# A change to a kernel

A Trainium2 kernel in raw Bass. Each change is traced through the code before it is run; then its result is given, and at the end why.

## The inputs

From the reference program:

~~~python
D_MODEL = 1024
BATCH = 1
SEQ = 512
DEPTH = 2
EPS = 1e-6
D_FF = 2816
GLA_HEADS = 4
GLA_DK = 128
GLA_DV = 256
GLA_GATE_RANK = 16
GLA_GATE_TAU = 16.0
GLA_CHUNK = 64
GLA_QK = GLA_HEADS * GLA_DK
GLA_V = GLA_HEADS * GLA_DV
SSD_HEADS = 16
SSD_HEADDIM = 64
SSD_STATE = 128
SSD_GROUPS = 2
SSD_CONV = 4
SSD_CHUNK = 128
SSD_INNER = SSD_HEADS * SSD_HEADDIM
SSD_BC = SSD_GROUPS * SSD_STATE
SSD_CONV_CH = SSD_INNER + 2 * SSD_BC
HY_IN_SIZES = (GLA_QK, GLA_QK, GLA_V, GLA_V, GLA_GATE_RANK, SSD_INNER, SSD_CONV_CH, SSD_HEADS)
HY_IN_WIDTH = 2 * GLA_QK + 2 * GLA_V + GLA_GATE_RANK + SSD_INNER + SSD_CONV_CH + SSD_HEADS
MIX_WIDTH = GLA_V + SSD_INNER
DSA_HEADS = 16
DSA_Q_RANK = 256
DSA_LATENT = 128
DSA_VDIM = 64
IDX_HEADS = 16
IDX_DIM = 64
TOPK_MAX = 256
Q_BLOCK = 128
REL_BUCKETS = 32
REL_MAX_DIST = 128
kernel_name = 'hybrid_gla_ssd_dsa_macaron'
~~~

The reference program's inputs, by name, type and shape:

~~~text
x: float32 [1, 512, 1024]
ffn_norm_g: float32 [2, 2, 1024]
ffn_w_gate: float32 [2, 2, 1024, 2816]
ffn_w_up: float32 [2, 2, 1024, 2816]
ffn_w_down: float32 [2, 2, 2816, 1024]
mix_norm_g: float32 [2, 1024]
hy_w_in: float32 [1, 1024, 5664]
gla_w_gate2: float32 [1, 16, 512]
gla_b_gate: float32 [1, 512]
gla_norm_g: float32 [1, 1024]
ssd_conv_w: float32 [1, 4, 1536]
ssd_conv_b: float32 [1, 1536]
ssd_dt_bias: float32 [1, 16]
ssd_a_log: float32 [1, 16]
ssd_d: float32 [1, 16]
ssd_norm_g: float32 [1, 1024]
hy_w_out: float32 [1, 2048, 1024]
dsa_w_dq: float32 [1, 1024, 256]
dsa_q_norm_g: float32 [1, 256]
dsa_w_uq: float32 [1, 256, 2048]
dsa_w_dkv: float32 [1, 1024, 128]
dsa_kv_norm_g: float32 [1, 128]
dsa_w_uv: float32 [1, 16, 128, 64]
dsa_w_o: float32 [1, 1024, 1024]
idx_w_q: float32 [1, 256, 1024]
idx_w_k: float32 [1, 1024, 64]
idx_ln_g: float32 [1, 64]
idx_ln_b: float32 [1, 64]
idx_w_w: float32 [1, 1024, 16]
rel_bias: float32 [32, 16]
final_norm_g: float32 [1024]
~~~

## The kernel

This version passes the check below. Parts that the changes do not touch are left out, as marked.

~~~python
from contextlib import ExitStack
import concourse.bass as bass
from concourse import mybir
F32 = mybir.dt.float32
F32R = mybir.dt.float32r
I32 = mybir.dt.int32
I8 = mybir.dt.int8
ALU = mybir.AluOpType
ACT = mybir.ActivationFunctionType
KB = 1024
P = 128
TOK = 512
D = 1024
KT = D // P
TT = TOK // P
# ... lines 16 to 18 left out
GH, GDK, GDV, GRANK, GTAU = 4, 128, 256, 16, 16.0
# ... lines 20 to 30 left out
LEVELS = 7
AH, AL, AV, AQR = 16, 128, 64, 256
# ... lines 33 to 39 left out
SLOTS = 4
UC = KT * P
PHASES = ((0, 8), (8, 8), (16, 6))
STAGES = ["ffn0", "mix0", "ffn1", "ffn2", "mix1", "ffn3"]
def build_program(nc, a, out):
    ctx = ExitStack()
    with ctx:
        def sb(name, shape, dt=F32):
            return ctx.enter_context(nc.sbuf_tensor(name, shape, dt))
        def sem(name):
            return ctx.enter_context(nc.semaphore(name))
        x = sb("x", [P, KT, TOK])
        H0 = nc.sbuf_base
# ... lines 53 to 57 left out
        ident = sb("ident", [P, P])
        ones = sb("ones", [P, P])
        sq = sb("sq", [P, 4, TOK])
        rs = sb("rs", [P, 4, 16])
        rms_rows = sb("rms_rows", [P, TOK])
        gains = sb("gains", [P, 176])
        pcols = sb("pcols", [P, 16])
        ps = ctx.enter_context(nc.psum_tensor("ps", [P, 8, 512], F32))
# ... lines 66 to 68 left out
        def at(name, shape, kb, dt=F32):
            return nc.alloc_sbuf_tensor_at(name, shape, dt, offset=A0 + int(kb * KB))
        act_hi = at("act_hi", [P, 8, TOK], 0, F32R)
        act_lo = at("act_lo", [P, 8, TOK], 16, F32R)
        silu_gate = at("silu_gate", [P, 2, TOK], 32)
        prod = at("prod", [P, 2, TOK], 36)
        x_in = at("x_in", [P, TT, D], 40)
# ... lines 76 to 83 stand in the diff
        o_hi = at("o_hi", [P, KT, TOK], 0, F32R)
        o_lo = at("o_lo", [P, KT, TOK], 16, F32R)
        gla_sums = at("gla_sums", [P, GH, TOK], 32)
        gla_level = at("gla_level", [P, 2, GH, TOK], 40)
        gla_attn = at("gla_attn", [P, TT, GH, P], 56)
# ... lines 89 to 91 left out
        masks = at("masks", [P, LEVELS + 1, P], 98, I8)
        tri = at("tri", [P, P], 99)
        gla_state = gla_level[:, 0, 0:2, :].rearrange("p a b -> p (a b)").rearrange("p (h v) -> p h v", h=GH)
# ... lines 95 to 148 left out
        UB, XB, un, xn = {}, {}, 0, KT
        for st in STAGES:
# ... lines 151 to 154 left out
        OPS, NORMS, XNORM = {}, {}, {}
        for st in STAGES:
# ... lines 157 to 167 left out
        for st, z in NORMS.items():
# ... lines 169 to 175 left out
        GROUP_BANKS = (2, 6, 4)
# ... lines 177 to 179 left out
        GAIN = {st: KT * int(st[3]) if st.startswith("ffn") else 32 + KT * int(st[3]) for st in STAGES}
# ... lines 181 to 186 left out
        for n in range(NUNITS):
            acc[n % SLOTS] += 16 * parts[n]
            LAND.append(acc[n % SLOTS])
# ... lines 190 to 196 stand in the diff
        x_upd = sem("x_upd")
        s_tap0, e_hi, e_lo = sem("s_tap0"), sem("e_hi"), sem("e_lo")
        y_gated = sem("y_gated")
# ... lines 200 to 202 left out
        r_silu, z_silu, z_out = sem("r_silu"), sem("z_silu"), sem("z_out")
        wg2_landed = sem("wg2_landed")
        silu_done, mul_done, ahi_done, alo_done = sem("silu_done"), sem("mul_done"), sem("ahi_done"), sem("alo_done")
# ... lines 206 to 213 stand in the diff
        g_zero, v_half_mm, v_half_out = sem("g_zero"), sem("v_half_mm"), sem("v_half_out")
        g_dec, g_decm, g_kt, g_kev, g_o, g_oev, g_st, g_S = (sem(n) for n in (
            "g_dec", "g_decm", "g_kt", "g_kev", "g_o", "g_oev", "g_st", "g_S"))
# ... lines 217 to 225 left out
        d_raw, d_kx, d_cen, d_kc, d_sq, d_ss, d_rs, d_bc = (sem("d_" + n) for n in ("raw", "index_k_raw", "cen", "index_k_centred", "sq", "ss", "rs", "bc"))
# ... lines 227 to 231 left out
        k_top, k_mask, k_causal = sem("k_top"), sem("k_mask"), sem("k_causal")
        R0, X0, V_ORDER = 9, 17, (1, 2, 3, 0)
# ... lines 234 to 240 stand in the diff
            def load(n, i, srcs):
                if n >= SLOTS or not isinstance(i, int):
                    sp.wait_ge(lo_ready, n - SLOTS + 1 + 4 * i)
                for dst, src in srcs:
                    sp.dma_start(dst, src).then_inc(raw_landed[n % SLOTS], 16)
# ... lines 246 to 249 left out
            def columns(n, w, c0, tiles, kt=KT):
                with sp.Fori(0, tiles // 4) as i:
# ... lines 252 to 254 left out
            with nc.allow_non_contiguous_dma(reason="a few hundred parameters, one number each"):
                x_rows = a["x"][0].rearrange("(t p) d -> p t d", p=P)
                sp.dma_start(prow[0:32, 0, :], a["ffn_norm_g"].rearrange("l a (k p) -> (l a k) p", p=P)).then_inc(ffn_gain_landed, 16)
                sp.dma_start(x_in[:, :, 0:D // 2], x_rows[:, :, 0:D // 2]).then_inc(x_landed[0], 16)
                first_gate, first_up = (kp(w[0, 0])[:, :, 0:P] for w in (wg, wu))
                sp.dma_start(slot(0), first_gate).then_inc(raw_landed[0], 16)
                sp.dma_start(x_in[:, :, D // 2:D], x_rows[:, :, D // 2:D]).then_inc(x_landed[1], 16)
                sp.dma_start(slot(1), first_up).then_inc(raw_landed[1], 16)
            def row_params():
                rows = [(0, 32, a["mix_norm_g"].rearrange("l (k p) -> (l k) p", p=P), 16),
                        (0, GB_B, a["gla_b_gate"].rearrange("l (k p) -> (l k) p", p=P), 4),
                        (0, GB_N, a["gla_norm_g"].rearrange("l (k p) -> (l k) p", p=P), 8),
                        (0, GB_CB, a["ssd_conv_b"].rearrange("l (k p) -> (l k) p", p=P), 12),
# ... lines 268 to 273 stand in the diff
            def column_params():
                dv = a["ssd_d"].rearrange("l (t two) -> (l two) t", two=2)
                for h in range(2):
                    sp.dma_start(pcols[h * 64:(h + 1) * 64, 0:8], dv[h:h + 1, :].to_broadcast([64, 8])).then_inc(cols_landed, 16)
                sp.dma_start(pcols[DT0:DT0 + SH, 8:9], a["ssd_dt_bias"].rearrange("l h -> h l")).then_inc(cols_landed, 16)
                sp.dma_start(pcols[DT0:DT0 + SH, 9:10], a["ssd_a_log"].rearrange("l h -> h l")).then_inc(cols_landed, 16)
                sp.dma_start(pcols[0:IDIM, 11:12], a["idx_ln_g"].rearrange("l h -> h l")).then_inc(cols_landed, 16)
                sp.dma_start(pcols[0:IDIM, 12:13], a["idx_ln_b"].rearrange("l h -> h l")).then_inc(cols_landed, 16)
                sp.dma_start(rel_bias_sb[:, :], a["rel_bias"]).then_inc(l_landed, 16)
                sp.dma_start(bucket_sb[:, :], a["bucket_onehot"]).then_inc(l_landed, 16)
            for st in STAGES:
                n = UB[st]
                if st.startswith("ffn"):
                    q = int(st[3])
                    g_src, u_src, d_src = (kp(w[q // 2, q % 2]) for w in (wg, wu, wd))
                    for f0, nf in PHASES:
                        first = n == 0
# ... lines 291 to 317 left out
                else:
# ... lines 319 to 324 left out
                    for j in range(2):
                        load(n + 4 + j, 0, [(slot(n + 4 + j, 2, 512), kp(a["idx_w_q"][0])[:, :, j * 512:(j + 1) * 512])])
# ... lines 327 to 339 stand in the diff
            pool.memset(ident[:, :], 0.0).then_inc(consts_ready, 1)
            pool.iota(ij[:, 0, :], pattern=[[1, P]], base=0, channel_multiplier=0).then_inc(iota_ready, 1)
            pool.iota(ij[:, 1, :], pattern=[[0, P]], base=0, channel_multiplier=1).then_inc(iota_ready, 1)
            pool.wait_ge(consts_ready, 2)
            pool.affine_select(out=ident[:, :], in_=ident[:, :], compare_op=ALU.not_equal, fill=1.0,
                               base=0, pattern=[[-1, P]], channel_multiplier=1).then_inc(consts_ready, 1)
            pool.wait_ge(l_ev, 2)
            pool.wait_ge(x_upd, 2 * KT)
            pool.dma_start(line_dram, line[:, :].rearrange("h (o c) -> h o c", o=1).to_broadcast([AH, SKEW, LINE])).then_inc(l_scr, 16)
            if "mix0" in STAGES:
                pool.wait_ge(x_upd, XB["mix0"])
# ... lines 351 to 355 left out
                pool.wait_ge(x_upd, XB["mix0"] + KT)
# ... lines 357 to 363 left out
            if "mix1" in STAGES:
                pool.wait_ge(x_upd, XB["ffn1"] if "mix0" in STAGES else KT)
# ... lines 366 to 384 left out
        def _(act):
            def produce_hi(n, i=0):
                if n >= NUNITS:
                    return
                s = n % SLOTS
                act.wait_ge(raw_landed[s], LAND[n] + 16 * i)
                if n >= SLOTS:
                    act.wait_ge(unit_used, n - SLOTS + 1 + 4 * i)
                act.activation(w_hi[:, s, :], w_raw[:, s, :], ACT.Copy).then_inc(hi_ready, 1)
            def next_x(st, xc, m):
                act.wait_ge(x_upd, xc + m + 1)
                if st in GAIN:
                    act.activation(h_hi[:, m, :], x[:, m, :], ACT.Copy,
                                   scale=gains[:, GAIN[st] + m:GAIN[st] + m + 1]).then_inc(ohi_done, 1)
# ... lines 399 to 404 stand in the diff
                return act.activation(squared_x[:, t, :], x_in[:, t, :], ACT.Square, accum_out=rs[:, 3, t:t + 1])
            def line_out():
                act.wait_ge(l_mm, 1)
# ... lines 408 to 414 stand in the diff
                act.activation(rms_rows[:, :], ps[:, SPREAD_BANK(st), :], ACT.Copy).then_inc(rb_ready, 1)
            def operand_hi(e, dst, between):
                for d in range(KT):
                    between(d)
                    act.wait_ge(omul_done, GATED[e] + d + 1)
                    act.activation(dst[:, d, :], sq[:, d % 4, :], ACT.Copy).then_inc(ohi_done, 1)
            def ffn(st, nxt):
# ... lines 422 to 448 left out
            def mix0(nxt):
                n = UB["mix0"]
                act.wait_ge(cols_landed, 16 * 6)
                produce_hi(n + SLOTS)
                rms_out("mix0")
                for t in range(1, 4):
                    produce_hi(n + t + SLOTS)
                act.wait_ge(g_gate_b, GH)
                g0, g1 = gla_level[:, 0, :, :], gla_level[:, 1, :, :]
                act.activation(g0, g1, ACT.Abs).then_inc(g_abs, 1)
                act.wait_ge(g_abs, 1)
# ... lines 460 to 467 stand in the diff
                    act.activation(gla_gate[:, v, :], gla_gate[:, v, :], ACT.Silu).then_inc(r_silu, 1)
                for s in range(8):
                    if s % 4 == 3:
                        for i, c in enumerate(V_ORDER):
                            if i < TT - 1:
                                act.wait_ge(v_half_mm, (TT - 1) * (s // 4) + i + 1)
                            else:
                                act.wait_ge(unit_used, n + 9 + s + 1)
# ... lines 476 to 484 stand in the diff
                               scale=1.0 / GTAU).then_inc(g_dec, 1)
                act.wait_ge(g_decm, 1)
                act.activation(gla_level[:, 1, :, :], gla_level[:, 1, :, :], ACT.Exp, scale=1.0 / GTAU).then_inc(g_dec, 1)
# ... lines 488 to 493 left out
                act.activation(dt_tmp[R, 0, :], dt_tmp[R, 0, :], ACT.Exp, scale=-1.0).then_inc(s_dt, 1)
                act.wait_ge(s_dt, 2)
                act.activation(dt_tmp[R, 0, :], dt_tmp[R, 0, :], ACT.Ln, bias=1.0).then_inc(s_dt, 1)
                act.activation(pcols[R, 10:11], pcols[R, 9:10], ACT.Exp).then_inc(s_dt, 1)
                for c in range(TT):
                    act.wait_ge(g_o, c + 1)
                    for b in range(2):
                        act.activation(gla_vT[:, 4 * b:4 * b + 4, c * P:(c + 1) * P],
                                       ps[:, 2 + b, :].rearrange("p (m t) -> p m t", m=4), ACT.Copy).then_inc(g_oev, 1)
                    if c < TT - 1:
                        r_gate(3 + c)
                for m in range(GVT):
                    if m == 0:
                        act.wait_ge(g_oev, 2 * TT)
                    act.activation(osq[:, m // 2, m % 2, :], gla_vT[:, m, :], ACT.Square).then_inc(sq_ready, 1)
# ... lines 509 to 515 left out
                def conv_silu(m):
                    act.wait_ge(s_conved, m + 1)
                    act.activation(xbc[:, m, :], sq[:, m % 2, :], ACT.Silu).then_inc(s_silu, 1)
                def decays(c):
                    acum_chunk, wt = acum_rows[:, c % 2, :, :], wtok[:, c % 2, :, :]
                    act.wait_ge(s_D, c + 1)
                    act.activation(ssd_attn[:, c % 2, :, :], ssd_attn[:, c % 2, :, :], ACT.Exp).then_inc(s_pexp, 1)
                    act.wait_ge(s_wd, c + 1)
                    act.activation(wt[:, 0, :], wt[:, 0, :], ACT.Exp).then_inc(s_w, 1)
                    act.activation(wt[:, 1, :], acum_chunk[:, :, P - 1], ACT.Exp).then_inc(s_ea, 1)
                    act.wait_ge(s_ea, 2 * c + 1)
                    act.activation(acum_chunk, acum_chunk, ACT.Exp).then_inc(s_ea, 1)
# ... lines 528 to 530 left out
                for m in range(XT):
                    produce_hi(n0 + m + SLOTS)
                    act.wait_ge(tile_out, 4 + X0 + m + 1)
                    if m >= 2:
                        act.wait_ge(s_silu, m - 1)
                    act.activation(sq[:, m % 2, :], conv_in[:, m % 2, 0:TOK], ACT.Identity, scale=gains[:, GB_CW + m:GB_CW + m + 1],
                                   bias=gains[:, GB_CB + m:GB_CB + m + 1]).then_inc(s_tap0, 1)
# ... lines 538 to 567 left out
            def mix1(nxt):
# ... lines 569 to 583 left out
                def q_out(t):
# ... lines 585 to 589 left out
                    act.activation(dst, ps[:, 4 + (T1 + t) % 4, :], ACT.Copy,
                                   scale=1.0 if t < KT else float(AL) ** -0.5).then_inc(tile_out, 1)
# ... lines 592 to 614 left out
                def values_out(k):
                    b, half = k // 2, k % 2
                    act.wait_ge(a_pv, 4 * k + 4)
                    act.activation(att_out[:, 4 * half:4 * half + 4, b * P:(b + 1) * P],
                                   ps[:, 6 + half, :].rearrange("p (m t) -> p m t", m=4), ACT.Copy).then_inc(a_o, 1)
                act.wait_ge(d_acc, (TT - 1) * IH)
                for r in range(NR + LAG + 4):
# ... lines 622 to 635 left out
                    if EARLY <= r < EARLY + KT:
                        d = r - EARLY
                        act.wait_ge(a_o, 2 * (TT - 1))
                        act.activation(o_hi[:, d, 0:TOK - P], att_out[:, d, 0:TOK - P], ACT.Copy).then_inc(e_hi, 1)
                for d in range(KT):
                    if d % 4 == 0:
                        act.wait_ge(a_o, 2 * TT - 1 + d // 4)
                    act.activation(o_hi[:, d, TOK - P:TOK], att_out[:, d, TOK - P:TOK], ACT.Copy).then_inc(ohi_done, 1)
# ... lines 644 to 650 left out
            act.activation(gains[:, 0:32], ps[:, 0, 0:32], ACT.Copy).then_inc(gains_ready, 1)
            act.wait_ge(gains_ready, 1)
            for m in range(KT):
                act.wait_ge(xt_done, m + 1)
                act.activation(h_hi[:, m, :], ps[:, 2 + m % 6, :], ACT.Copy, scale=gains[:, m:m + 1]).then_inc(ohi_done, 1)
                if m in (0, 3):
                    produce_hi(m // 3)
# ... lines 658 to 660 left out
            squares(3).then_inc(ss_done, 1)
            produce_hi(2)
            produce_hi(3)
            for k, st in enumerate(STAGES):
                nxt = (STAGES + ["final"])[k + 1]
                if st.startswith("ffn"):
                    ffn(st, nxt)
                elif st == "mix0":
# ... lines 669 to 674 stand in the diff
                if n >= NUNITS:
                    return
                s = n % SLOTS
                dve.wait_ge(hi_ready, n + 1 + 4 * i)
                dve.tensor_tensor(w_lo[:, s, :], w_raw[:, s, :], w_hi[:, s, :].bitcast(F32),
                                  ALU.subtract).then_inc(lo_ready, 1)
# ... lines 681 to 685 left out
            def newton(val, y, t):
                step(dve.tensor_scalar(t.bitcast(I32), val.bitcast(I32), 1, None, ALU.logical_shift_right))
                step(dve.tensor_scalar(y.bitcast(I32), t.bitcast(I32), -1.0, float(0x5f3759df), ALU.mult, ALU.add))
                for r in range(3):
                    step(dve.scalar_tensor_tensor(out=t, in0=y, scalar=-0.5, in1=y, op0=ALU.mult, op1=ALU.mult))
                    step(dve.tensor_tensor(t, t, val, ALU.mult))
                    last = dve.scalar_tensor_tensor(out=y, in0=t, scalar=1.5, in1=y, op0=ALU.add, op1=ALU.mult)
# ... lines 693 to 704 stand in the diff
                if st in GAIN:
                    dve.wait_ge(ohi_done, OPS[st] + m + 1)
                    dve.scalar_tensor_tensor(out=h_lo[:, m, :], in0=x[:, m, :], scalar=gains[:, GAIN[st] + m:GAIN[st] + m + 1],
                                             in1=h_hi[:, m, :].bitcast(F32), op0=ALU.mult, op1=ALU.subtract).then_inc(opnd_ready, 1)
            def add_square(st, m):
                if m:
                    dve.wait_ge(sq_ready, KT * NORMS[st] + m + 1)
                    if m > 1:
                        dve.wait_ge(sq_added, (KT - 1) * XNORM[st] + m - 1)
                    dve.tensor_tensor(sq[:, 3, :], sq[:, 3, :], sq[:, m % 2, :], ALU.add).then_inc(sq_added, 1)
            def add_groups(xc, n, m):
                if m == 0:
                    dve.wait_ge(grp_ready, 1)
                else:
                    dve.wait_ge(x_upd, xc + m)
# ... lines 720 to 722 left out
                dve.wait_ge(grp_steps, 3 * m + 2)
                dve.tensor_tensor(xgrp[:, 0, :], xgrp[:, 0, :], xgrp[:, 1, :], ALU.add).then_inc(grp_steps, 1)
                dve.wait_ge(grp_steps, 3 * m + 3)
# ... lines 726 to 740 stand in the diff
                rsqrt(NORMS[nxt], TT, 1.0 / D, SUM_BANK(nxt))
            def operand(z, o, src, bank, hi, lo, gated):
                dve.wait_ge(bc_done, z + 1)
                def low(d):
                    dve.wait_ge(ohi_done, o + d + 1)
                    dve.tensor_tensor(lo[:, d, :], sq[:, d % 4, :], hi[:, d, :].bitcast(F32),
                                      ALU.subtract).then_inc(opnd_ready, 1)
                for d in range(KT):
# ... lines 749 to 752 left out
                    dve.tensor_tensor(sq[:, d % 4, :], src[:, d, :], ps[:, bank(d), :], ALU.mult).then_inc(omul_done, 1)
# ... lines 754 to 756 left out
            def add_x(xc, n, i, j, scale, bank=None):
                dve.wait_ge(unit_used, n + 1 + j + 4 * i)
                dve.wait_ge(x_upd, xc)
                xt = x[:, bass.ds(4 * i + j, 1), :] if not isinstance(i, int) else x[:, 4 * i + j:4 * i + j + 1, :]
                b = 4 + j if bank is None else bank
                dve.scalar_tensor_tensor(out=xt, in0=ps[:, b:b + 1, :], scalar=scale, in1=xt,
                                         op0=ALU.mult, op1=ALU.add).then_inc(x_upd, 1)
            def ffn(st, nxt):
# ... lines 765 to 767 left out
                for ph, (f0, nf) in enumerate(PHASES):
                    f = fb + f0
                    def pair(i):
                        for j in range(2):
                            produce_lo(n + 2 * j + SLOTS, i)
                            if ph == 0 and j == 0 and isinstance(i, int):
                                dve.wait_ge(rb_ready, XNORM[st] + 1)
# ... lines 775 to 803 left out
            def mix0(nxt):
                n = UB["mix0"]
                dve.wait_ge(cols_landed, 16 * 6)
                dve.wait_ge(gains_ready, 3)
                def tile(t, dst, scale=None):
                    u = n + t + (8 if t >= R0 else 0) + (KT if t >= X0 else 0)
                    dve.wait_ge(unit_used, u + 1)
                    src = ps[0:dst.shape[0], 4 + t % 4, :]
                    if scale is None:
                        dve.tensor_tensor(dst, src, rms_rows[0:dst.shape[0], :], ALU.mult).then_inc(tile_out, 1)
                    else:
                        dve.scalar_tensor_tensor(out=dst, in0=src, scalar=scale, in1=rms_rows[:, :], op0=ALU.mult,
                                                 op1=ALU.mult).then_inc(tile_out, 1)
                R = slice(DT0, DT0 + SH)
                produce_lo(n + SLOTS)
                dve.wait_ge(rb_ready, XNORM["mix0"] + 1)
                dve.wait_ge(unit_used, n + 1)
                dve.tensor_tensor(sq[0:GRANK, 0, :], ps[0:GRANK, 4, :], rms_rows[0:GRANK, :], ALU.mult).then_inc(g_glr, 1)
                dve.tensor_tensor(small[R, :], ps[R, 4, :], rms_rows[R, :], ALU.mult).then_inc(tile_out, 1)
                def gate_sums():
                    g1 = gla_level[:, 1, :, :]
                    dve.wait_ge(g_abs, 3)
                    dve.scalar_tensor_tensor(out=g1, in0=g1, scalar=0.0, in1=gla_level[:, 0, :, :], op0=ALU.min,
                                             op1=ALU.subtract).then_inc(g_scan, 1)
                    dve.wait_ge(g_scan, 1)
                    for h in range(GH):
# ... lines 830 to 846 stand in the diff
                    s = 1 << (LEVELS - 1 - l)
                    b4, m4 = level(gla_sums[:, :, :], s), level(gla_level[:, l % 2, :, :], s)
                    ref = b4[:, :, 0, s - 1:s].to_broadcast([P, GH * TOK // (2 * s), s])
                    if l >= 2:
# ... lines 851 to 856 stand in the diff
                    dve.wait_ge(g_exp, l + 1)
                    dve.tensor_tensor(m4[:, :, 0, :], m4[:, :, 0, :], level(gla_k[:, :, :], s)[:, :, 0, :], ALU.mult).then_inc(g_mul, 1)
                    dve.tensor_tensor(m4[:, :, 1, :], m4[:, :, 1, :], level(gla_q[:, :, :], s)[:, :, 1, :], ALU.mult).then_inc(g_mul, 1)
                def masked(l):
                    for c in range(TT):
# ... lines 862 to 864 left out
                        dve.copy_predicated(gla_attn[:, c, :, :], masks[:, l:l + 1, :].to_broadcast([P, GH, P]),
                                            ps[:, c, :].rearrange("p (h t) -> p h t", h=GH)).then_inc(g_mask, 1)
                dve.wait_ge(g_zero, 1)
# ... lines 868 to 878 stand in the diff
                dve.wait_ge(g_mul, 2 * LEVELS)
                b3 = gla_sums[:, :, :].rearrange("p h (c t) -> p (h c) t", t=P)
# ... lines 881 to 898 stand in the diff
                    dve.wait_ge(s_dt, 4)
                    dve.scalar_tensor_tensor(out=small[R, :], in0=small[R, :], scalar=0.0, in1=dt_tmp[R, 0, :],
                                             op0=ALU.max, op1=ALU.add).then_inc(s_dta, 1)
# ... lines 902 to 904 left out
                    for c in range(TT):
                        dve.tensor_tensor_scan(dt_tmp[R, 2, c * P:(c + 1) * P], ones[R, :], dt_tmp[R, 1, c * P:(c + 1) * P], 0.0,
                                               ALU.mult, ALU.add).then_inc(s_acum, 1)
                for c in range(TT - 1):
                    for h in range(GH):
                        dve.wait_ge(g_st, GH * c + 2 * (h // 2) + 2)
# ... lines 911 to 913 left out
                        else:
                            dve.wait_ge(g_o, c + 1)
                            dve.wait_ge(g_S, GH * (c - 1) + h + 1)
                            dve.scalar_tensor_tensor(out=gla_state[:, h, :], in0=gla_state[:, h, :], scalar=gla_chunk_decay[:, h, c:c + 1], in1=src,
                                                     op0=ALU.mult, op1=ALU.add).then_inc(g_S, 1)
# ... lines 919 to 924 left out
                for h in range(0, GH, 2):
                    dve.wait_ge(sq_ready, KT * z + 2 * h + 4)
                    dve.tensor_tensor(osq[:, h:h + 2, 0, :], osq[:, h:h + 2, 0, :], osq[:, h:h + 2, 1, :], ALU.add).then_inc(sq_paired, 1)
                r_tile(6)
                def gated(m):
                    dve.wait_ge(sq_ready, KT * z + m + 1)
# ... lines 931 to 1193 left out
            dve.sem_inc(sq_ready, KT)
            dve.sem_inc(sq_added, KT - 1)
# ... lines 1196 to 1199 left out
            dve.sem_inc(tile_out, 4)
# ... lines 1201 to 1217 left out
            def keep_x(m):
                dve.tensor_copy(x[:, m, :], ps[:, 2 + m % 6, :]).then_inc(x_upd, 1)
            dve.wait_ge(gains_ready, 1)
# ... lines 1221 to 1228 left out
            rsqrt(0, TT, 1.0 / D)
            produce_lo(2)
            for m in (2, 3, 4):
                keep_x(m)
            produce_lo(3)
            for k, st in enumerate(STAGES):
                nxt = (STAGES + ["final"])[k + 1]
                if st.startswith("ffn"):
                    ffn(st, nxt)
                elif st == "mix0":
                    mix0(nxt)
# ... lines 1240 to 1254 stand in the diff
                s = n % SLOTS
                pe.wait_ge(lo_ready, n + 1 + 4 * i)
                for k in range(nk):
# ... lines 1258 to 1260 left out
                    pe.matmul(ps[:, bank, :], wh, rh[:, k, :], start=k == 0, stop=False)
                    pe.matmul(ps[:, bank, :], wh, rl[:, k, :], start=False, stop=False)
                    mm = pe.matmul(ps[:, bank, :], wl, rh[:, k, :], start=False, stop=k == nk - 1)
# ... lines 1264 to 1286 left out
            def very_first_units():
                def turn(m):
                    pe.wait_ge(x_landed[m // 4], 16)
                    if m >= 6:
                        pe.wait_ge(x_upd, m - 5)
# ... lines 1292 to 1294 left out
                def block(u, k):
                    if k == 0:
                        pe.wait_ge(gains_ready, 1)
# ... lines 1298 to 1321 left out
                pe.wait_ge(x_upd, 3)
                spread(NORMS[STAGES[0]], [SPREAD_BANK(STAGES[0])])
                pe.wait_ge(x_upd, 5)
            def bias_line_and_params():
                pe.wait_ge(l_landed, 32)
# ... lines 1327 to 1334 stand in the diff
                    mm = pe.matmul(ps[:, bank, c0 + t:c0 + t + P], src[:, t * P:(t + 1) * P], ones[:, :], start=True, stop=True, skip_group_check=True)
                return mm
            def sumsq_x(st):
                bank = SUM_BANK(st)
                pe.wait_ge(sq_added, (KT - 1) * (XNORM[st] + 1))
                for t in range(TT):
                    mm = pe.matmul(ps[:, bank, t:t + P], sq[:, 3, t * P:(t + 1) * P], ones[:, :], start=True, stop=True, skip_group_check=True)
                mm.then_inc(ss_done, 1)
            def spread(z, banks):
                pe.wait_ge(rstd_ready, z + 1)
                for b, bank in enumerate(banks):
# ... lines 1346 to 1352 left out
            def ffn(st, nxt):
# ... lines 1354 to 1356 left out
                for ph, (f0, nf) in enumerate(PHASES):
                    f = fb + f0
                    def pair(i):
                        first = ph == 0 and isinstance(i, int)
# ... lines 1361 to 1379 left out
                    if st == STAGES[0] and ph == 0:
                        pe.wait_ge(x_upd, KT)
# ... lines 1382 to 1401 left out
            def mix0(nxt):
# ... lines 1403 to 1408 left out
                for h in range(GH):
                    pe.matmul(ps[:, h, :], small[0:GRANK, h * P:(h + 1) * P], sq[0:GRANK, 0, :], start=True, stop=True).then_inc(g_gate_mm, 1)
                for t in range(4, 9):
                    pe.wait_ge(tile_out, t + 1)
# ... lines 1413 to 1424 left out
                def v_unit(s):
# ... lines 1426 to 1428 left out
                    for i, c in enumerate(V_ORDER):
                        if s == 0:
                            pe.wait_ge(tile_out, R0 + i + 1)
# ... lines 1432 to 1446 left out
                level(LEVELS)
                def r_unit(v):
                    t = R0 + v
                    if v < 4:
                        pe.wait_ge(v_half_out, TT + v + 1)
# ... lines 1452 to 1465 stand in the diff
                        pe.wait_ge(g_S, GH * c)
                    else:
                        pe.wait_ge(g_kev, TT)
                        pe.wait_ge(v_half_out, 2 * TT)
                    for m in range(GVT):
                        h, vt = m // 2, m % 2
                        dst = ps[:, 2 + m // 4, (m % 4) * P:(m % 4 + 1) * P]
                        if c:
                            pe.matmul(dst, gla_state[:, h, vt * P:(vt + 1) * P], gla_q[:, h, c * P:(c + 1) * P], start=True, stop=False, skip_group_check=True)
                        mm = pe.matmul(dst, gla_v[:, c, m * P:(m + 1) * P], gla_attn[:, c, h, :], start=c == 0, stop=True, skip_group_check=True)
                    mm.then_inc(g_o, 1)
                    if c < TT - 1:
                        for h in range(GH):
                            pe.matmul(ps[:, h // 2, (h % 2) * GDV:(h % 2 + 1) * GDV], gla_k_turned[:, c, h, :],
                                      gla_v[:, c, h * GDV:(h + 1) * GDV], start=True, stop=True, skip_group_check=True).then_inc(g_st, 1)
# ... lines 1481 to 1483 left out
                pe.wait_ge(g_S, GH * (TT - 1))
# ... lines 1485 to 1491 left out
                for h in range(GH):
                    pe.wait_ge(sq_paired, h // 2 + 1)
                    sums(osq[:, h, 0, :], h * TT).then_inc(ss_done, 1)
# ... lines 1495 to 1504 left out
                pe.wait_ge(tile_out, R0 + 7 + 1)
# ... lines 1506 to 1514 left out
                for m in range(2, KT):
                    if m == 3:
                        pe.wait_ge(tile_out, 4 + R0 + GVT)
# ... lines 1518 to 1573 left out
                for m in range(KT):
                    u, bank = n0 + m, GROUP_BANKS[m % 3]
# ... lines 1576 to 1594 left out
            def mix1(nxt):
# ... lines 1596 to 1718 left out
                for m in range(KT):
                    if m >= 4:
                        pe.wait_ge(x_upd, XB["mix1"] + m - 3)
# ... lines 1722 to 1724 left out
            pe.transpose(ps[:, 0, 0:32], prow[0:32, 0, :], ident[0:32, 0:32]).then_inc(ffn_gain_turned, 1)
            for k, st in enumerate(STAGES):
                nxt = (STAGES + ["final"])[k + 1]
                if st.startswith("ffn"):
                    ffn(st, nxt)
                elif st == "mix0":
# ... lines 1731 to 1745 stand in the diff
        "dsa_w_dq", "dsa_q_norm_g", "dsa_w_uq", "dsa_w_dkv", "dsa_kv_norm_g", "dsa_w_uv", "dsa_w_o",
        "idx_w_q", "idx_w_k", "idx_ln_g", "idx_ln_b", "idx_w_w", "rel_bias"]
def _CONSTS():
# ... lines 1749 to 1772 left out
~~~

## The check

Each version is built for the chip and then run in the instruction-level simulator with its race detector on. The run must end, and the outputs must be finite and agree with the reference within bounds. A version can fail by a data race, a semaphore race, a deadlock, NaN or inf, wrong values, a read of memory that it has not written, or a refusal by the build. The simulator fills memory that was never written with NaN and refuses most reads of bytes that still belong to an earlier tile.

## Change 1, to the kernel above

~~~diff
--- before.py
+++ after.py
@@ -76,8 +76,8 @@
         squared_x = at("squared_x", [P, TT, D], 0)
         prow = at("prow", [P, 2, P], 56)
         ij = at("ij", [P, 4, P], 57, I32)
-        gfin = at("gfin", [P, D], 60)
-        otile = at("otile", [P, 2, D], 64)
+        otile = at("otile", [P, TT, D], 64)
+        x_gained = nc.alloc_sbuf_tensor_at("x_gained", [P, KT, TOK], F32, offset=H0)
         gla_q = at("gla_q", [P, GH, TOK], 0)
         gla_k = at("gla_k", [P, GH, TOK], 8)
         gla_v = at("gla_v", [P, TT, GH * GDV], 16)
@@ -190,7 +190,7 @@
         raw_landed = [sem(f"raw_landed{s}") for s in range(SLOTS)]
         hi_ready, lo_ready, unit_used = sem("hi_ready"), sem("lo_ready"), sem("unit_used")
         consts_ready, iota_ready, mask_steps = sem("consts_ready"), sem("iota_ready"), sem("mask_steps")
-        par_landed, cols_landed, gfin_landed = sem("par_landed"), sem("cols_landed"), sem("gfin_landed")
+        par_landed, cols_landed = sem("par_landed"), sem("cols_landed")
         x_landed = [sem("x_landed_low"), sem("x_landed_high")]
         ffn_gain_landed, ffn_gain_turned = sem("ffn_gain_landed"), sem("ffn_gain_turned")
         xt_done, par_done, gains_ready = sem("xt_done"), sem("par_done"), sem("gains_ready")
@@ -206,8 +206,8 @@
         sq_ready, sq_added, ss_done = sem("sq_ready"), sem("sq_added"), sem("ss_done")
         rsq_steps, rstd_ready, bc_done = sem("rsq_steps"), sem("rstd_ready"), sem("bc_done")
         omul_done, ohi_done, opnd_ready = sem("omul_done"), sem("ohi_done"), sem("opnd_ready")
-        fin_t, fin_ready = sem("fin_t"), sem("fin_ready")
-        stored = [sem("stored_even"), sem("stored_odd")]
+        x_gained_ready, fin_t = sem("x_gained_ready"), sem("fin_t")
+        low_half_out, high_half_out, stored = sem("low_half_out"), sem("high_half_out"), sem("stored")
         tile_out = sem("tile_out")
         g_glr, g_gate_mm, g_gate_b, g_abs, g_scan = sem("g_glr"), sem("g_gate_mm"), sem("g_gate_b"), sem("g_abs"), sem("g_scan")
         g_diff, g_exp, g_mul, g_lvl, g_mask = sem("g_diff"), sem("g_exp"), sem("g_mul"), sem("g_lvl"), sem("g_mask")
@@ -234,7 +234,7 @@
         T1 = X0 + XT if "mix0" in STAGES else 0
         wg, wu, wd = a["ffn_w_gate"], a["ffn_w_up"], a["ffn_w_down"]
         w_in, w_out = a["hy_w_in"][0], a["hy_w_out"][0]
-        GB_B, GB_N, GB_CB, GB_SN, GB_Q, GB_KV, GB_CW = 48, 52, 60, 72, 80, 82, 128
+        GB_B, GB_N, GB_CB, GB_SN, GB_Q, GB_KV, GB_F, GB_CW = 48, 52, 60, 72, 80, 82, 83, 128
         block = ctx.enter_context(nc.Block())
         @block.sync
         def _(sp):
@@ -268,6 +268,7 @@
                         (0, GB_SN, a["ssd_norm_g"].rearrange("l (k p) -> (l k) p", p=P), 8),
                         (0, GB_Q, a["dsa_q_norm_g"].rearrange("l (k p) -> (l k) p", p=P), 2),
                         (0, GB_KV, a["dsa_kv_norm_g"], 1),
+                        (0, GB_F, a["final_norm_g"].rearrange("(k p) -> k p", p=P), KT),
                         (1, 0, a["ssd_conv_w"].rearrange("l w (k p) -> (l w k) p", p=P), 48)]
                 for c, r, src, cnt in rows:
                     sp.dma_start(prow[r:r + cnt, c, :], src).then_inc(par_landed, 16)
@@ -327,13 +328,11 @@
                     for j in range(4):
                         load(n + 6 + j, 0, [(slot(n + 6 + j, 2, 512), kp(a["dsa_w_uq"][0])[:, :, j * 512:(j + 1) * 512])])
                     n = columns(n + 10, kp(a["dsa_w_o"][0]), 0, KT)
-            sp.wait_ge(x_upd, xn)
-            sp.dma_start(gfin[:, :], a["final_norm_g"].rearrange("(o n) -> o n", o=1).to_broadcast([P, D])).then_inc(gfin_landed, 16)
             for t in range(TT):
-                sp.wait_ge(fin_ready, 2 * t + 2)
-                sp.dma_start(out[0, t * P:(t + 1) * P, :], otile[:, t % 2, :]).then_inc(stored[t % 2], 16)
-            sp.wait_ge(stored[0], 32)
-            sp.wait_ge(stored[1], 32)
+                for c, half_out in ((0, low_half_out), (1, high_half_out)):
+                    sp.wait_ge(half_out, t + 1)
+                    sp.dma_start(out[0, t * P:(t + 1) * P, c * 512:(c + 1) * 512], otile[:, t, c * 512:(c + 1) * 512]).then_inc(stored, 16)
+            sp.wait_ge(stored, 16 * 2 * TT)
         @block.gpsimd
         def _(pool):
             pool.memset(ones[:, :], 1.0).then_inc(consts_ready, 1)
@@ -399,6 +398,8 @@
                 if m >= 3:
                     act.wait_ge(sq_added, (KT - 1) * XNORM[st] + m - 2)
                 act.activation(sq[:, m % 2 if m else 3, :], x[:, m, :], ACT.Square).then_inc(sq_ready, 1)
+                if st == "final":
+                    act.activation(x_gained[:, m, :], x[:, m, :], ACT.Copy, scale=gains[:, GB_F + m:GB_F + m + 1]).then_inc(x_gained_ready, 1)
             def squares(t):
                 act.wait_ge(x_landed[0], 16)
                 act.wait_ge(x_landed[1], 16)
@@ -408,7 +409,7 @@
                 act.activation(line[:, 0:TOK], ps[0:AH, 6, :], ACT.Copy).then_inc(l_ev, 1)
                 act.wait_ge(par_done, 2)
                 act.activation(line[:, TOK:LINE], ps[0:AH, 7, 0:P], ACT.Copy).then_inc(l_ev, 1)
-                act.activation(gains[:, 32:83], ps[:, 7, P + 32:P + 83], ACT.Copy).then_inc(gains_ready, 1)
+                act.activation(gains[:, 32:91], ps[:, 7, P + 32:P + 91], ACT.Copy).then_inc(gains_ready, 1)
                 act.activation(gains[:, GB_CW:GB_CW + 48], ps[:, 7, 2 * P:2 * P + 48], ACT.Copy).then_inc(gains_ready, 1)
             def rms_out(st):
                 act.wait_ge(bc_done, NORMS[st] + 1)
@@ -460,8 +461,13 @@
                 act.activation(g0, g0, ACT.Exp, scale=-1.0).then_inc(g_abs, 1)
                 act.wait_ge(g_abs, 2)
                 act.activation(g0, g0, ACT.Ln, bias=1.0).then_inc(g_abs, 1)
-                for t in range(4, 9):
+                def level_exp(l):
+                    act.wait_ge(g_diff, 2 * (l + 1))
+                    act.activation(gla_level[:, l % 2, :, :], gla_level[:, l % 2, :, :], ACT.Exp, scale=1.0 / GTAU).then_inc(g_exp, 1)
+                for t in range(4, 8):
                     produce_hi(n + t + SLOTS)
+                level_exp(0)
+                produce_hi(n + 8 + SLOTS)
                 def r_gate(v):
                     produce_hi(n + 17 + v + SLOTS)
                     act.wait_ge(tile_out, 4 + R0 + v + 1)
@@ -476,9 +482,8 @@
                             act.activation(gla_v[:, c, 512 * (s // 4):512 * (s // 4) + 512], ps[:, 4 + c, :], ACT.Copy,
                                            scale=rs[:, 1, c:c + 1]).then_inc(v_half_out, 1)
                     produce_hi(n + 9 + s + SLOTS)
-                    if s < LEVELS:
-                        act.wait_ge(g_diff, 2 * (s + 1))
-                        act.activation(gla_level[:, s % 2, :, :], gla_level[:, s % 2, :, :], ACT.Exp, scale=1.0 / GTAU).then_inc(g_exp, 1)
+                    if 0 < s < LEVELS:
+                        level_exp(s)
                 act.wait_ge(g_lvl, TT * LEVELS)
                 act.activation(gla_level[:, 0, :, :], gla_sums[:, :, :], ACT.Exp, scale=1.0 / GTAU).then_inc(g_dec, 1)
                 act.activation(gla_chunk_decay[:, :, :], gla_sums[:, :, :].rearrange("p h (c t) -> p h c t", t=P)[:, :, :, P - 1], ACT.Exp,
@@ -669,6 +674,10 @@
                     mix0(nxt)
                 else:
                     mix1(nxt)
+            act.wait_ge(rstd_ready, NORMS["final"] + 1)
+            for t in range(TT):
+                act.wait_ge(fin_t, t + 1 if t < 3 else 2 * TT)
+                act.activation(otile[:, t, 0:512], ps[:, t, :], ACT.Copy, scale=rs[:, 1, t:t + 1]).then_inc(low_half_out, 1)
         @block.vector
         def _(dve):
             def produce_lo(n, i=0):
@@ -693,12 +702,12 @@
                     if r < 2:
                         step(last)
                 return last
-            def rsqrt(z, c, scale, bank=2):
+            def rsqrt(z, c, scale, bank=2, stride=1):
                 dve.wait_ge(ss_done, SS[z] + (GH if z == NORMS.get("gla") else 1))
                 if z:
                     dve.wait_ge(bc_done, z)
                 val, y, t = rs[:, 0, 0:c], rs[:, 1, 0:c], rs[:, 2, 0:c]
-                sums = ps[:, bank, 0:c] if z else rs[:, 3, 0:c]
+                sums = ps[:, bank, 0:(c - 1) * stride + 1:stride] if z else rs[:, 3, 0:c]
                 step(dve.tensor_scalar(val, sums, scale, EPS, ALU.mult, ALU.add))
                 newton(val, y, t).then_inc(rstd_ready, 1)
             def next_low(st, m):
@@ -726,15 +735,20 @@
                 dve.tensor_tensor(x[:, m, :], x[:, m, :], xgrp[:, 0, :], ALU.add).then_inc(x_upd, 1)
             def last_updates(xc, n, scale, nxt, groups=None):
                 for m in range(KT):
+                    if nxt == "final" and m == KT - 1:
+                        add_square(nxt, m - 1)
                     if groups:
                         groups(xc, n, m)
                     else:
                         add_x(xc, n, m // 4, m % 4, scale)
-                    if m:
+                    if m and not (nxt == "final" and m == KT - 1):
                         next_low(nxt, m - 1)
                         add_square(nxt, m - 1)
                     if m < KT - 1:
                         produce_lo(n + m + SLOTS)
+                if nxt == "final":
+                    rsqrt(NORMS[nxt], TT, 1.0 / D, 3, P)
+                    return
                 next_low(nxt, KT - 1)
                 add_square(nxt, KT - 1)
                 produce_lo(n + KT - 1 + SLOTS)
@@ -830,17 +844,6 @@
                         for c in range(TT):
                             dve.tensor_tensor_scan(gla_sums[:, h, c * P:(c + 1) * P], ones[:, :], gla_level[:, 1, h, c * P:(c + 1) * P], 0.0,
                                                    ALU.mult, ALU.add).then_inc(g_scan, 1)
-                for t in range(1, 9):
-                    if t == 5:
-                        gate_sums()
-                    produce_lo(n + t + SLOTS)
-                    tile(t, gla_q[:, t - 1, :] if t < 5 else gla_k[:, t - 5, :], float(GDK) ** -0.5 if t < 5 else None)
-                    if t == 3:
-                        for h in range(GH):
-                            dve.wait_ge(g_gate_mm, h + 1)
-                            dve.tensor_scalar(gla_level[:, 1, h, :], ps[:, h, :], gains[:, GB_B + h:GB_B + h + 1], None,
-                                              ALU.add).then_inc(g_gate_b, 1)
-                dve.wait_ge(g_scan, 1 + GH * TT)
                 def level(m, s):
                     return m.rearrange("p h t -> p (h t)").rearrange("p (n two s) -> p n two s", two=2, s=s)
                 def diff(l):
@@ -851,6 +854,19 @@
                         dve.wait_ge(g_lvl, TT * (l - 1))
                     dve.tensor_tensor(m4[:, :, 0, :], ref, b4[:, :, 0, :], ALU.subtract).then_inc(g_diff, 1)
                     dve.tensor_tensor(m4[:, :, 1, :], b4[:, :, 1, :], ref, ALU.subtract).then_inc(g_diff, 1)
+                for t in range(1, 9):
+                    if t == 5:
+                        gate_sums()
+                    if t == 7:
+                        dve.wait_ge(g_scan, 1 + GH * TT)
+                        diff(0)
+                    produce_lo(n + t + SLOTS)
+                    tile(t, gla_q[:, t - 1, :] if t < 5 else gla_k[:, t - 5, :], float(GDK) ** -0.5 if t < 5 else None)
+                    if t == 3:
+                        for h in range(GH):
+                            dve.wait_ge(g_gate_mm, h + 1)
+                            dve.tensor_scalar(gla_level[:, 1, h, :], ps[:, h, :], gains[:, GB_B + h:GB_B + h + 1], None,
+                                              ALU.add).then_inc(g_gate_b, 1)
                 def mult(l):
                     s = 1 << (LEVELS - 1 - l)
                     m4 = level(gla_level[:, l % 2, :, :], s)
@@ -868,11 +884,13 @@
                 def r_tile(v):
                     tile(R0 + v, gla_gate[:, v, :])
                     produce_lo(n + 17 + v + SLOTS)
+                dve.wait_ge(tile_out, 4 + R0)
+                mult(0)
                 for s in range(8):
-                    if s < LEVELS:
+                    if 0 < s < LEVELS:
                         diff(s)
                     produce_lo(n + 9 + s + SLOTS)
-                    if s < LEVELS:
+                    if 0 < s < LEVELS:
                         mult(s)
                     if s:
                         masked(s - 1)
@@ -881,18 +899,17 @@
                 m3 = gla_level[:, 1, :, :].rearrange("p h (c t) -> p (h c) t", t=P)
                 dve.wait_ge(g_lvl, TT * LEVELS)
                 dve.tensor_tensor(m3, b3[:, :, P - 1:P].to_broadcast([P, GH * TT, P]), b3, ALU.subtract).then_inc(g_decm, 1)
-                r_tile(0)
                 masked(LEVELS)
-                dve.wait_ge(g_dec, 1)
-                dve.tensor_tensor(gla_q[:, :, :], gla_q[:, :, :], gla_level[:, 0, :, :], ALU.mult).then_inc(g_decm, 1)
-                r_tile(1)
                 dve.wait_ge(g_dec, 3)
                 dve.tensor_tensor(gla_k[:, :, :], gla_k[:, :, :], gla_level[:, 1, :, :], ALU.mult).then_inc(g_decm, 1)
-                r_tile(2)
-                dve.wait_ge(g_decm, 3)
+                dve.tensor_tensor(gla_q[:, :, :], gla_q[:, :, :], gla_level[:, 0, :, :], ALU.mult).then_inc(g_decm, 1)
+                r_tile(0)
+                dve.wait_ge(g_decm, 2)
                 for c in range(TT):
                     dve.wait_ge(g_kt, c + 1)
                     dve.tensor_copy(gla_k_turned[:, c, :, :], ps[:, c, :].rearrange("p (h k) -> p h k", h=GH)).then_inc(g_kev, 1)
+                r_tile(1)
+                r_tile(2)
                 dve.wait_ge(tile_out, 5)
                 dve.tensor_scalar(small[R, :], small[R, :], pcols[R, 8:9], None, ALU.add).then_inc(s_dta, 1)
                 def dt_sums():
@@ -1240,15 +1257,9 @@
                 else:
                     mix1(nxt)
             dve.wait_ge(rstd_ready, NORMS["final"] + 1)
-            dve.wait_ge(gfin_landed, 16)
             for t in range(TT):
-                if t >= 2:
-                    dve.wait_ge(stored[t % 2], 16)
-                for c in range(2):
-                    dve.wait_ge(fin_t, 2 * t + c + 1)
-                    dve.scalar_tensor_tensor(out=otile[:, t % 2, c * 512:(c + 1) * 512], in0=ps[:, 4 + (2 * t + c) % 4, :],
-                                             scalar=rs[:, 1, t:t + 1], in1=gfin[:, c * 512:(c + 1) * 512],
-                                             op0=ALU.mult, op1=ALU.mult).then_inc(fin_ready, 1)
+                dve.wait_ge(fin_t, TT + t)
+                dve.tensor_scalar(otile[:, t, 512:1024], ps[:, 4 + t, :], rs[:, 1, t:t + 1], None, ALU.mult).then_inc(high_half_out, 1)
         @block.tensor
         def _(pe):
             def unit(n, bank, rh, rl, nk, i=0, ready=None):
@@ -1327,8 +1338,8 @@
                 pe.wait_ge(x_upd, 2 * KT)
                 pe.matmul(ps[0:AH, 6, :], rel_bias_sb[:, :], bucket_sb[:, 0:TOK], start=True, stop=True)
                 pe.matmul(ps[0:AH, 7, 0:P], rel_bias_sb[:, :], bucket_sb[:, TOK:LINE], start=True, stop=True, skip_group_check=True).then_inc(l_mm, 1)
-                pe.wait_ge(par_landed, 16 * 8)
-                pe.transpose(ps[:, 7, P:P + 83], prow[0:83, 0, :], ident[0:83, 0:83]).then_inc(par_done, 1)
+                pe.wait_ge(par_landed, 16 * 9)
+                pe.transpose(ps[:, 7, P:P + 91], prow[0:91, 0, :], ident[0:91, 0:91]).then_inc(par_done, 1)
                 pe.transpose(ps[:, 7, 2 * P:2 * P + 48], prow[0:48, 1, :], ident[0:48, 0:48]).then_inc(par_done, 1)
             def sums(src, c0, bank=2):
                 for t in range(TT):
@@ -1452,14 +1463,16 @@
                     else:
                         pe.wait_ge(tile_out, t + 1)
                     unit(n + t + 8, 4 + t % 4, h_hi, h_lo, KT)
-                for v in range(3):
-                    r_unit(v)
-                pe.wait_ge(g_decm, 3)
+                r_unit(0)
+                pe.wait_ge(g_decm, 2)
                 for c in range(TT):
                     pe.wait_ge(g_mask, TT * LEVELS + c + 1)
                     for h in range(GH):
                         mm = pe.transpose(ps[:, c, h * P:(h + 1) * P], gla_k[:, h, c * P:(c + 1) * P], ident[:, :])
                     mm.then_inc(g_kt, 1)
+                r_unit(1)
+                r_unit(2)
+                pe.wait_ge(g_decm, 3)
                 for c in range(TT):
                     if c:
                         pe.wait_ge(g_oev, 2 * c)
@@ -1731,15 +1744,37 @@
                     mix0(nxt)
                 else:
                     mix1(nxt)
-            sumsq_x("final")
-            for t in range(TT):
-                for c in range(2):
-                    if 2 * t + c >= 4:
-                        pe.wait_ge(fin_ready, 2 * t + c - 3)
-                    for m in range(4):
-                        mm = pe.transpose(ps[:, 4 + (2 * t + c) % 4, m * P:(m + 1) * P],
-                                          x[:, 4 * c + m, t * P:(t + 1) * P], ident[:, :])
-                    mm.then_inc(fin_t, 1)
+            def last_squares(j, first):
+                for t in range(TT):
+                    mm = pe.matmul(ps[:, 3, t * P:(t + 1) * P], sq[:, j, t * P:(t + 1) * P], ones[:, :],
+                                   start=first and t == 0, stop=not first, skip_group_check=True)
+                return mm
+            def turn_back(t, m):
+                return pe.transpose(ps[:, t if m < 4 else 4 + t, (m % 4) * P:(m % 4 + 1) * P], x_gained[:, m, t * P:(t + 1) * P], ident[:, :])
+            pe.wait_ge(sq_added, (KT - 1) * (XNORM["final"] + 1) - 1)
+            last_squares(3, True)
+            pe.wait_ge(x_gained_ready, 4)
+            for t in range(3):
+                for m in range(4):
+                    mm = turn_back(t, m)
+                mm.then_inc(fin_t, 1)
+                if t == 0:
+                    pe.wait_ge(sq_ready, KT * (NORMS["final"] + 1))
+                    last_squares(1, False).then_inc(ss_done, 1)
+            pe.wait_ge(x_gained_ready, KT - 1)
+            for t in range(3):
+                for m in range(4, KT - 1):
+                    turn_back(t, m)
+            pe.wait_ge(x_gained_ready, KT)
+            for t in range(3):
+                turn_back(t, KT - 1).then_inc(fin_t, 1)
+            for m in range(4, KT):
+                mm = turn_back(3, m)
+            mm.then_inc(fin_t, 1)
+            pe.wait_ge(rstd_ready, NORMS["final"] + 1)
+            for m in range(4):
+                mm = turn_back(3, m)
+            mm.then_inc(fin_t, 1)
 _INS = ["x", "ffn_norm_g", "ffn_w_gate", "ffn_w_up", "ffn_w_down", "mix_norm_g", "final_norm_g",
         "hy_w_in", "gla_w_gate2", "gla_b_gate", "gla_norm_g", "ssd_conv_w", "ssd_conv_b", "ssd_dt_bias", "ssd_a_log",
         "ssd_d", "ssd_norm_g", "hy_w_out",
~~~

### Trace

1. Hunks in order.
 - Tensors: `gfin` goes; `otile` becomes `[P, TT, D]` (64..80 KB past A0); `x_gained`, 16 KB, is placed at H0.
 - Semaphores: `gfin_landed`, `fin_ready` and the `stored` pair go; `x_gained_ready`, `low_half_out`, `high_half_out` and a single `stored` come.
 - `GB_F = 83`; a ninth row DMA; `par_landed` waits 16*9; the transpose takes 91 rows; the gains copy is 32:91.
 - SP stores halves. ACT scales x into `x_gained`.
 - mix0: level 0's diff, exp and mult move earlier. `g_decm` steps 2 and 3 swap (k, then q); k transposes move between r_unit(0) and r_unit(1).
 - DVE `last_updates` and `rsqrt` get a final form with a stride. PE gets `last_squares` and `turn_back`. ACT and DVE each write half of the output.

2. Parameters. The tuple has eight names and eight values. Rows are mix_norm, b_gate, gla_norm, conv_b, ssd_norm, q_norm, kv_norm, final_norm and conv_w: nine, so 144 = 16*9. Final gains fill rows 83..90; KV holds 82, so nothing overlaps. The transpose fills bank 7 columns 128..218, below 256 where the conv rows start. ACT copies 160..218 into gains 32..90; `GB_CW` is 128. `gains[:, 83+m]` is gain m*128+p, which matches tile m of x. The same ACT instruction writes 32..90, so any ordering that serves the mix0 gain columns serves these too.

3. `x_gained` at H0. Whatever lies first after x is in left-out lines 53 to 57; it is presumably an operand such as `h_hi`. Does something in ffn3 still read it? ACT writes tile m only after `act.wait_ge(x_upd, xc + m + 1)`, which follows a down unit's `unit_used`. The last phase's down units follow all gate/up units on PE, and matmuls complete in order. Readers of `h_hi` and `h_lo` are therefore finished. The exact occupant cannot be read from the printed lines.

4. `otile` at 64..80 KB. In ffn3 the printed tenants end at 40 KB, and the mixer tenants are dead after ffn3 has run. Its writes follow `rstd_ready` for the final norm. Each half is written once, so no slot is reused.

5. Sum of squares. In `last_updates` for "final": m=1..6 call add_square(0..5); at m=7 add_square(6) goes first, then the update, and the second call is skipped. Tile 0's square starts sq[3], and six adds give tiles 0..6. PE waits `(KT-1)*(XNORM+1)-1`, exactly six adds. Tile 7's square goes to sq[:, 1]. ACT overwrites sq[1] after `sq_added` has five adds, and the fifth reads tile 5 from slot 1. PE waits `sq_ready` for KT*(N+1) before `last_squares(1, False)`. No wait for the missing seventh add remains in the printed final code, since `sumsq_x("final")` is gone.

6. Accumulation in bank 3. First pass: t=0 has start=True, which clears the whole bank's bits (the Trainium skill's PSUM page); t=1..3 have start=False on disjoint columns with clear bits, so they overwrite. Second pass: start=False, bits set, so all four add. Does any transpose clear those bits in between? Between the passes only turn_back(0, 0..3) runs, into bank 0. Others use banks 1, 2 and 4..7. Bank 3 is rewritten only after `rstd_ready`. The group survives.

7. `rsqrt(..., 3, P)`: the slice is `0:385:128`, columns 0, 128, 256 and 384, four values against `[P, 4]` outputs. Each is the token sum for block t. `ss_done` rises once, as before. DVE reading fp32 from PSUM with one PSUM input is legal. The earlier sequence of `produce_lo` calls after the return point concerns units beyond NUNITS, and next_low does nothing for final.

8. PSUM banks against the last updates. add_x for m=4..7 reads banks 4..7. PE writes 4, 5, 6 after `x_gained_ready` 7, so x_upd for tiles 4, 5, 6 is done; DVE may still read bank 7 for tile 7. Bank 7 is written after `x_gained_ready` 8. Banks 0..2 were last read in the gate/up work, which the down units depend on. No collision appears, provided ffn3 uses add_x with the default banks; the call is left out.

9. `fin_t`: three rises for low halves t=0..2 (1..3), then t=0..2 high (4, 5, 6), then t=3 high (7), then t=3 low (8). DVE waits 4, 5, 6, 7; ACT waits 1, 2, 3, 8. Each names exactly its own bank, and PE completes in order. A rise to 4 implies bank 4 is complete: tiles 4..6, then 7. PE then writes 5 while DVE reads 4, different banks. Rows t*128 of `out` get columns c*512, matching low tiles m<4.

10. Stores. Eight DMAs add 128; the only wait is 128 = 16*2*TT, so no intermediate count is trusted. `low_half_out` has ACT alone as incrementer and `high_half_out` has DVE alone.

11. Early level 0. DVE at t=7 waits `g_scan` 17, then diff(0) writes gla_level[0], whose last reader (the min/subtract) is under that wait. ACT's level_exp(0) sits after produce_hi(n+11). DVE before t=7 needs hi units up to n+10: available. ACT's produce_hi(n+11) needs unit_used n+8; PE's unit n+7 needs lo_ready from t=3. No cycle. At t=8 DVE needs hi n+12, after level_exp(0), whose `g_diff` 2 came at t=7.

12. `dve.wait_ge(tile_out, 4 + R0)`: could 13 be out of reach? PE's waits `t + 1` before bank reuse imply a base of 4; small plus tiles 1..8 make nine, so 13. mult(0) waits g_exp 1 and both operands are written. diff(1) then writes gla_level[1], whose scans ended by g_scan 17. The remaining `0 < s` guards keep the counts at 14 diffs, 7 exps and 14 mults.

13. `g_decm`: subtract 1, k 2, q 3. ACT's second Exp waits 1 and gives g_dec 3; DVE waits that, and it also covers gla_level[0] from g_dec 1. masked(LEVELS) comes first, so the level matmuls have read q and k. PE turns gla_k at 2, right for k; gla_q is used after the wait on 3. gla_state, aliasing gla_level[0], is written after g_st, which follows that wait.

14. Slots around the moved r units. r_tile(0) needs hi n+21; ACT needs unit_used n+18, met by r_unit(0). r_unit(1) and (2) use units n+18 and n+19, whose lo parts came at s=5 and 6. DVE's kt copies wait only for PE transposes, which need `g_decm` 2 and masks already issued. r_tile(1) then waits r_unit(1), behind no DVE work. ACT lines 488 to 493 are left out, but the retained order of r tiles before the dt work suits them. No cycle.

15. Weighing. No certain fault is found. The riskiest new access is `x_gained` over the region at H0, closed by `act.wait_ge(x_upd, xc + m + 1)`; next is the bank 3 group, closed by `start=first and t == 0` and the `rstd_ready` wait. The remaining doubt is in left-out placements. The forecast is a pass.

Verdict before the run: it passes the check (chance of passing: 85 in 100).

### Result

The version passed the check.

## Why change 1 passed

A near version failed with a data race:

~~~text
RaceCondition: Single-core race (core 0)
READ(gla_k_60) without proper synchronization with prior op WRITE(gla_k_60) which is DVE instruction #318, but this READ is only synchronized with DVE instructions through #316.
Prior Instruction I-4642 : DVE TensorTensor wait:S[unit_used]>=76 out=[dt.float32@gla_k_60_set+1024:[[2048, 128], [1, 512]]] in=[dt.float32@ps_set+3584:[[4096, 128], [1, 512]], dt.float32@rms_rows_set:[[512, 128], [1, 512]]] op=AluOpType.mult  update:S[tile_out]++1
[cut]
~~~

From that version to this one:

~~~diff
--- before.py
+++ after.py
@@ -885,4 +885,5 @@
                     tile(R0 + v, gla_gate[:, v, :])
                     produce_lo(n + 17 + v + SLOTS)
+                dve.wait_ge(tile_out, 4 + R0)
                 mult(0)
                 for s in range(8):
~~~

The change runs `mult(0)` right after the loop `for t in range(1, 9)`. That loop's last trip, t=8, writes `gla_k[:, t - 5, :]`, head 3, with an update of `tile_out`; `mult(0)` then reads `gla_k` and `gla_q` on the same engine. Program order on the Vector engine does not make such a read safe; the Trainium skill's Vector engine page says the DRAIN after every op does not make a same-engine read-after-write safe, and that AWS's compiler treats one as needing a semaphore.

`dve.wait_ge(tile_out, 4 + R0)` waits for 13: the base of 4, the `small` tile and tiles 1 to 8. It therefore covers the final `gla_k` write.

The near version differs only by lacking that line. Its message names a `TensorTensor` with `op=AluOpType.mult`, `out` at `gla_k_60_set+1024`, width 512, updating `tile_out`. Taking the offset in bytes beside a row step of 2048, no printed head fits; in elements of a 4 x 512 row it would be head 2, which t=7 writes. The read is synchronized only through DVE instruction #316, while the write is #318. The remaining waits, such as `g_exp` at 1, reach back only to `diff(0)`, which was issued before tiles 7 and 8. The reader is likely the first multiply of `mult(0)`; the message does not name it.

On a chip. No chip run of this version is shown, and a pass in the simulator leaves that open.

The trace in hindsight. Step 12 decided it: it recounts 13 and says "mult(0) waits g_exp 1 and both operands are written". It asked only whether the wait could be reached, and never stated that `g_exp` alone leaves tiles 7 and 8 unordered. Step 15 ranked `x_gained` as "the riskiest new access", while the near run points to the `gla_k` read.

Step 14 is false in "r_tile(1) then waits r_unit(1), behind no DVE work": `r_tile(1)` stands behind the four `gla_k_turned` copies; the order is still free of a cycle. Step 13 miscounts in "ACT's second Exp waits 1 and gives g_dec 3": the `gla_chunk_decay` Exp is the second, and the one that waits for `g_decm` is the third; the counts it uses still hold. Steps 3, 8, 14 and 15 rest partly on left-out lines; the pass settles, in the simulator, the doubts over H0 and the default banks.

To carry over. When a Vector read is moved up next to the Vector instructions that write its operand, check for a semaphore wait whose count includes the last of those writes, since queue order does not supply it.
